# A change to a kernel

A Trainium2 kernel in raw Bass. Each change is traced through the code before it is run; then its result is given, and at the end why.

## The inputs

From the reference program:

~~~python
D_MODEL = 1024
BATCH = 1
SEQ = 256
DEPTH = 4
N_MIXERS = 3
N_MEM = 256
GRID_W = 64
HEAD_DIM = 64
ROPE_THETA = 10000.0
LN_EPS = 1e-5
RMS_EPS = 1e-6
MASK_VALUE = -1e30
FNET_GROUPS = 4
GQA_Q_HEADS = D_MODEL // HEAD_DIM
GQA_KV_HEADS = GQA_Q_HEADS // 4
Q_BLOCK = 128
DIL_PAIRS = ((128, 1), (512, 4), (2048, 16))
DIL_GROUPS = len(DIL_PAIRS)
DIL_HEADS = D_MODEL // HEAD_DIM
DIL_WIDTH = DIL_GROUPS * DIL_HEADS * HEAD_DIM
MEM_HEADS = 4
MEM_WIDTH = MEM_HEADS * HEAD_DIM
BRANCH_WIDTH = D_MODEL
INNER = BRANCH_WIDTH + MEM_WIDTH
TAIL = INNER + MEM_WIDTH
COLS_A = TAIL
COLS_B = GQA_Q_HEADS * HEAD_DIM + 2 * GQA_KV_HEADS * HEAD_DIM + TAIL
COLS_C = 3 * DIL_WIDTH + TAIL
N_LAYERS_A = (DEPTH + 2) // 3
N_LAYERS_B = (DEPTH + 1) // 3
N_LAYERS_C = DEPTH // 3
DEEPNORM_ALPHA = (2.0 * DEPTH) ** 0.25
DEEPNORM_BETA = (8.0 * DEPTH) ** -0.25
DEPTH_2 = 2
CHUNK = 128
D_MIX = D_MODEL
GMLP_HEADS = 4
GMLP_HEAD_DIM = 64
GMLP_W = GMLP_HEADS * GMLP_HEAD_DIM
SSD_HEADS = 6
def setup_inputs(seed=0):
    out = dict(first_inputs(seed))
    for name, value in second_inputs(seed + 1).items():
        if name != "x":
            out[name + "_2"] = value
    return out
def setup_inputs(seed=0):
    import zlib
    import numpy as np
    out = dict(_drawn_inputs(seed))
    spreads = {}
    factors = {'mem': 2.999,
     'w_mem_kv': 2.778,
     'q_norm_g': 8.0,
     'k_norm_g': 8.0,
     'gmlp_v_norm_g_2': 21.351,
     'gmlp_b_s_2': 8.0,
     'ssd_conv_b_2': 2.865,
     'ssd_norm_g_2': 4.023,
     'mla_q_norm_g_2': 8.0,
     'mla_kv_norm_g_2': 8.0,
     'final_norm_g_2': 22.465,
     'norm_mlp_g_2': 2.864}
    for name, (base, spread) in spreads.items():
        noise = np.random.default_rng([zlib.crc32(name.encode()), seed]).standard_normal(out[name].shape)
        drawn = base * np.exp(spread * noise) if base else spread * noise
        out[name] = __import__('jax').numpy.asarray(drawn.astype(out[name].dtype))
    for name, factor in factors.items():
        out[name] = (out[name] * factor).astype(out[name].dtype)
    return out
~~~

## The kernel

This version passes the check below. Parts that the changes do not touch are left out, as marked.

~~~python
from contextlib import ExitStack
import numpy as np
import concourse.bass as bass
from concourse import mybir
F32 = mybir.dt.float32
F32R = mybir.dt.float32r
I32 = mybir.dt.int32
ACT = mybir.ActivationFunctionType
ALU = mybir.AluOpType
AX = mybir.AxisListType
P = 128
S = 256
NB = S // P
D = 1024
KT = D // P
DH = 64
N_MEM = 256
MASKED = -1e30
BIG = 3.0e38
# ... lines 20 to 25 left out
PROBS = 4
HEADS_AHEAD = PROBS - 1
KV_HEADS = HEADS // 4
ALPHA = 8.0 ** 0.25
# ... lines 30 to 32 left out
SSD_H = 6
SSD_W = SSD_H * DH
XBC = SSD_W + 256
Q_RANK = 384
# ... lines 37 to 41 left out
C_UV, C_Z, C_XBC = 0, UV, UV + SSD_W
C_DT = C_XBC + XBC
C_CKV = C_DT + SSD_H + Q_RANK
DTQ = SSD_H + Q_RANK
KVR = KV_RANK + M_ROPE
HALF = GW // 2 + 1
RAW_SLOTS = 3
SPLIT_SLOTS = 3
# ... lines 50 to 101 left out
def build(nc, A, out):
    _, n_kept = constants()
    with ExitStack() as ctx:
# ... lines 105 to 109 left out
        h_hi = sb("h_hi", [P, KT, S], F32R)
        h_lo = sb("h_lo", [P, KT, S], F32R)
# ... lines 112 to 125 left out
        masked = sb("masked", [P, 2, 512])
        prob = sb("prob", [P, PROBS, 512])
        probT = sb("probT", [P, 2, 512])
        split_t = sb("split_t", [P, 2, 512])
# ... lines 130 to 132 left out
        bank = [ctx.enter_context(nc.psum_tensor(f"bank{i}", [P, 512], F32)) for i in range(8)]
# ... lines 134 to 136 left out
        ident = K("ident")
        class Steps:
            def __init__(self, name):
                self.sem = ctx.enter_context(nc.semaphore(name))
                self.order, self.made, self.unit = {}, 0, {}
                every.append(self)
            def at(self, key):
                return self.order.setdefault(key, len(self.order) + 1)
            def after(self, key):
                return self.sem, self.at(key)
            def next(self, key):
                self.made += 1
                assert self.at(key) == self.made, (key, self.at(key), self.made)
                self.unit[key] = len(units) - 1
                return 1
        every = []
        product_done = Steps("product_done")
        act_read = Steps("act_read")
        dve_read = Steps("dve_read")
        tiles_read = Steps("tiles_read")
        tiles_scaled = Steps("tiles_scaled")
# ... lines 158 to 162 left out
        tables_rounded = Steps("tables_rounded")
        tables_split = Steps("tables_split")
# ... lines 165 to 171 stand in the diff
        h_rounded = Steps("h_rounded")
        h_ready = Steps("h_ready")
# ... lines 174 to 220 left out
        left = {}
# ... lines 222 to 260 left out
        cqt = view(7936, NB, DTQ)
# ... lines 262 to 273 left out
        mkvT = gate[:, 4:10, :]
        conv = prob[:, :, :].rearrange("p a b -> p (a b)")[:, 0:1280].rearrange("p (t s) -> p t s", t=5)
# ... lines 276 to 281 stand in the diff
        a_neg = row[:, 652:664].rearrange("p (l h) -> p l h", l=2)
        d_skip = row[:, 664:676].rearrange("p (l h) -> p l h", l=2)
        def ln_cols(i):
            if i == 0:
                return col_a[:, 0:8], col_a[:, 8:16]
            return col_a[:, 16 + 8 * (i - 1):24 + 8 * (i - 1)], col_a[:, 48 + 8 * (i - 1):56 + 8 * (i - 1)]
        col_at, n_b = {}, 0
        for nm, n in (("mix", 8), ("mlp", 8), ("conv_w", 20), ("conv_b", 5), ("cq", 3), ("ckv", 2), ("ssd", 3), ("bs", 4)):
            col_at[nm] = (n_b, n)
            n_b += 2 * n
        assert n_b == N_COL_B
        def col(nm, l):
# ... lines 294 to 300 stand in the diff
        block = ctx.enter_context(nc.Block())
        def rows_of(w, k0, kts, c0, n):
            return w[k0:k0 + kts * P, c0:c0 + n].rearrange("(k p) n -> p k n", p=P), kts, n
        LAYERS = [("a", 0), ("b", 0), ("c", 0), ("a", 1)]
        LAYER_NAMES = [f"{k}{j}" for k, j in LAYERS] + [("d0", "mix")]
        BY_SCALAR = [(0, 0), (0, 1), (1, 1)]
# ... lines 307 to 317 left out
        C_BANK = {}
# ... lines 319 to 338 left out
        A_GATE_BANK, A_SPECTRUM_BANK = (2, 5, 1, 2, 7), (0, 4, 6, 7)
        B_PAIRS = [("m", p) for p in range(2)] + [("h", p) for p in range(8)]
        B_OUT_BANK, B_TURN_BANK = 7, (3, 6)
        B_CHUNK_BANK = ((2, 3), (0, 2), (0, 1))
# ... lines 343 to 349 left out
        def _(pe):
            def unit(source):
# ... lines 352 to 360 left out
            def hT(k, b=None):
# ... lines 362 to 378 left out
            def feature_major(key, b, source, act, reader=act_read, hidden=None, between=None):
# ... lines 380 to 384 left out
                _, kts, n = source
                tiles = n // P
                step = kts if hidden is None else 2
                for k0 in range(0, kts, step):
                    if hidden is not None:
                        pe.wait_ge(h_ready.sem, h_ready.at((hidden, k0 // 2)))
                    for m in range(tiles):
                        for k in range(k0, k0 + step):
                            i = mm3(o[:, m * S:(m + 1) * S], [a[:, k, m * P:(m + 1) * P] for a in w], act(k),
                                    k + m == 0, k == kts - 1 and m == tiles - 1)
                    if between is not None and k0 == 0:
# ... lines 396 to 402 stand in the diff
                    left[banks[b]] = reader.after(keys[b])
                o = [bank[banks[b]] for b in range(NB)]
                k0 = 0
                for s, source in enumerate(sources):
                    u, w = unit(source)
                    _, kts, n = source
                    step = kts if hidden is None else 2
                    for k2, b in [(k2, b) for k2 in range(0, kts, step) for b in range(NB)]:
                        last_unit = s == len(sources) - 1
                        for k in range(k2, k2 + step):
                            if hidden is not None and b == 0 and k % 2 == 0:
# ... lines 414 to 419 stand in the diff
                            i.then_inc(product_done.sem, product_done.next(keys[b]))
                        elif b == NB - 1:
                            i.then_inc(product_done.sem, product_done.next(("unit", u)))
                    unit_done[u] = keys[NB - 1] if last_unit and closed else ("unit", u)
                    k0 += kts
            def transposes(key, b, ins, reader, width=P):
                if b in left:
                    pe.wait_ge(*left[b])
                left[b] = reader.after(key)
# ... lines 429 to 432 left out
            def hidden_from_rows(L, b0):
                for b in range(NB):
                    for j in range(4):
                        if b == 0:
                            pe.wait_ge(rows_normal.sem, rows_normal.at((L, 0, j // 2)))
                            if b0 + j in left:
                                pe.wait_ge(*left[b0 + j])
                            left[b0 + j] = tiles_read.after((L, "zt", j))
                        elif j < 2:
                            pe.wait_ge(rows_normal_v.sem, rows_normal_v.at(L))
                        else:
                            pe.wait_ge(rows_normal.sem, rows_normal.at((L, 1, 1)))
                        for m in range(2):
                            k = 2 * j + m
                            i = nc.tensor.transpose(bank[b0 + j][:, m * S + b * P:m * S + (b + 1) * P], z[:, b, k * P:(k + 1) * P], ident)
                        if b == NB - 1:
                            i.then_inc(product_done.sem, product_done.next((L, "zt", j)))
            def turn_rows(L, b, js=range(4)):
# ... lines 451 to 457 stand in the diff
                        pe.wait_ge(*left[n_b])
                    left[n_b] = (tiles_scaled if b == 0 and j != 1 else tiles_read).after((L, "zt", b, j))
# ... lines 460 to 465 stand in the diff
                    if banks[b] in left:
                        pe.wait_ge(*left[banks[b]])
                    left[banks[b]] = reader.after(keys[b])
                    for kh in range(2):
# ... lines 470 to 472 left out
                        for k in range(4):
                            if k % 2 == 0:
                                pe.wait_ge(h_ready.sem, h_ready.at((L, b, 2 * kh + k // 2)))
                            m = mm3(bank[banks[b]][:, :], hT(4 * kh + k, b), (hi[:, k, :], lo[:, k, :]), kh + k == 0, kh == 1 and k == 3)
                        if kh == 1:
                            m.then_inc(product_done.sem, product_done.next(keys[b]))
                            unit_done[u] = keys[b]
                        elif b == 1:
                            m.then_inc(product_done.sem, product_done.next(("unit", u)))
# ... lines 482 to 484 left out
            def stream_tiles(L, added, n):
                for j in (2 * n, 2 * n + 1):
                    if 4 + j in left:
                        pe.wait_ge(*left[4 + j])
                    left[4 + j] = tiles_read.after((L, "zt", j))
                    for b in range(NB):
                        pe.wait_ge(dve_read.sem, dve_read.at((*added, n, b)))
                        for m in range(2):
                            k = 2 * j + m
                            i = nc.tensor.transpose(bank[4 + j][:, m * S + b * P:m * S + (b + 1) * P], x[:, b, k * P:(k + 1) * P], ident)
                    i.then_inc(product_done.sem, product_done.next((L, "zt", j)))
            def residual(L, n, bs=range(NB)):
# ... lines 497 to 510 stand in the diff
                for b in bs:
                    for k in range(kts):
# ... lines 513 to 520 stand in the diff
                        m.then_inc(product_done.sem, product_done.next(("unit", u)))
                unit_done[u] = (L, "wo", n, NB - 1) if k0 == 4 else ("unit", u)
            pe.wait_ge(ident_loaded, 16)
# ... lines 524 to 545 left out
            for li, (kind, j) in enumerate(LAYERS):
# ... lines 547 to 554 left out
                if kind == "a":
                    w = A["w_in_a"][j]
                    def spectrum():
# ... lines 558 to 560 left out
                        for g, b in [(g, b) for g in range(4) for b in range(NB)] if j == 0 else [(g, b) for b in range(NB) for g in range(4)]:
                            n_b = f1_bank(j, g, b)
# ... lines 563 to 637 left out
                    gate_product(2)
                    tokens(3)
# ... lines 640 to 645 stand in the diff
                    residual(L, 1)
                    out_unit(L, li, 1, 8, 2)
                    out_unit(L, li, 1, 0, 4)
                elif kind == "b":
                    w = A["w_in_b"][0]
                    def half_chunk(c, kh):
                        banks = B_CHUNK_BANK[c]
                        u, (hi, lo) = unit(rows_of(w, kh * 512, 4, c * 512, 512))
                        for b in range(NB):
                            if kh == 0:
                                if banks[b] in left:
                                    pe.wait_ge(*left[banks[b]])
# ... lines 658 to 663 left out
                                m.then_inc(product_done.sem, product_done.next(("unit", u)))
# ... lines 665 to 794 left out
                                m.then_inc(product_done.sem, product_done.next(("unit", u)))
# ... lines 796 to 810 left out
                                m.then_inc(product_done.sem, product_done.next(("unit", u)))
# ... lines 812 to 827 left out
                                    pe.wait_ge(act_read.sem, act_read.at((L, "xt", p // 2, g, t)))
# ... lines 829 to 947 left out
                if li < len(LAYERS) - 1:
                    for b in range(NB):
# ... lines 950 to 985 stand in the diff
                    u, ws = open_unit[L, nm, kh]
                    for b in bs:
# ... lines 988 to 991 left out
                        if kh == 1:
                            i.then_inc(product_done.sem, product_done.next((L, nm, b)))
                        elif b == NB - 1:
                            i.then_inc(product_done.sem, product_done.next(("unit", u)))
# ... lines 996 to 1005 left out
                        pe.wait_ge(row_scales.sem, row_scales.at(((L, "mix"), b)))
# ... lines 1007 to 1012 left out
                        pe.wait_ge(latent_normal.sem, latent_normal.at((L, "cq" if t < 2 else "ck", b)))
# ... lines 1014 to 1124 left out
                def turned(p):
                    for h in (2 * p, 2 * p + 1):
                        pe.wait_ge(probs_normal.sem, probs_normal.at((L, h)))
                        transposes((L, "t", h), MLA_TURN_BANK[h % 2], [prob[:, h % PROBS, k * P:(k + 1) * P] for k in range(3)], act_read)
# ... lines 1129 to 1143 left out
                def mix_out(n, kh, bs=range(NB)):
# ... lines 1145 to 1153 left out
                    for k, b in steps:
# ... lines 1155 to 1160 left out
                        if kh == 1 and k == 3:
                            i.then_inc(product_done.sem, product_done.next((L, "wo", n, b)))
                        elif k == 3 and b == NB - 1:
                            i.then_inc(product_done.sem, product_done.next(("unit", u)))
                    unit_done[u] = (L, "wo", n, NB - 1) if kh == 1 else ("unit", u)
# ... lines 1166 to 1172 stand in the diff
                turn_latents(0)
                turn_latents(1)
# ... lines 1175 to 1220 left out
                def up(e):
                    for u in range(2):
                        feature_major((L, "up", e, u), (2 * e + u) % 4,
                                      rows_of(A["mlp_w1_2"][l], 0, KT, (2 * e + u) * 256, 256), hT,
                                      hidden=(L, "mlp") if e + u == 0 else None,
                                      between=(lambda: stream_tiles((L, "mlp"), (L, "wo"), 1)) if e + u == 0 else None)
# ... lines 1227 to 1298 left out
        def _(act):
# ... lines 1300 to 1305 left out
            def round_weights(key, ahead=SPLIT_SLOTS):
                for u in range(w_rounded.made, min(N_UNITS, product_done.unit[key] + 1 + ahead)):
                    round_unit(u)
            def evac(key, dst, src, func=ACT.Copy, scale=1.0, bias=0.0, ahead=SPLIT_SLOTS):
                round_weights(key, ahead)
                act.wait_ge(product_done.sem, product_done.at(key))
                args = {} if func == ACT.Copy else {"bias": bias}
                nc.scalar.activation(dst, src, func, scale=scale, **args).then_inc(act_read.sem, act_read.next(key))
            def flat2(a):
                return a.rearrange("p a b -> p (a b)")
            def hidden_hi(L, nxt, tiles, tiles_there):
                for j in range(4):
                    act.wait_ge(tiles_there.sem, tiles_there.at((L, "zt", j)))
                    nc.scalar.activation(flat2(h_hi[:, 2 * j:2 * j + 2, :]), tiles[:, j % 2, :], ACT.Copy)\
                        .then_inc(h_rounded.sem, h_rounded.next((nxt, j)))
# ... lines 1321 to 1323 left out
                act.wait_ge(there.sem, there.made if there is tiles_scaled else there.at((L, "zt", b, j)))
                nc.scalar.activation(h_hi[:, 2 * j:2 * j + 2, b * P:(b + 1) * P], tile_slot(j), ACT.Copy).then_inc(h_rounded.sem, h_rounded.next((nxt, b, j)))
            def normal_rows(L, b, n):
                act.wait_ge(row_stats.sem, row_stats.at((L, b)))
                nc.scalar.activation(z[:, b, n * 512:(n + 1) * 512], bank[2 * n + b][:, :], ACT.Identity,
                                     scale=S_(8 + b, 1), bias=S_(10 + b, 1)).then_inc(rows_normal.sem, rows_normal.next((L, b, n)))
# ... lines 1330 to 1335 left out
                    act.wait_ge(product_done.sem, product_done.at((L, "zt", 0, j)))
# ... lines 1337 to 1340 left out
                    ins.then_inc(tiles_scaled.sem, tiles_scaled.next((L, "zt", 0, j)))
# ... lines 1342 to 1365 left out
            for li, (kind, j) in enumerate(LAYERS):
# ... lines 1367 to 1479 left out
                else:
# ... lines 1481 to 1566 left out
                    nc.scalar.activation(flat2(gate[:, 8:10, :]), flat2(gate[:, 8:10, :]), ACT.Silu).then_inc(gate_ready.sem, gate_ready.next((L, "early")))
# ... lines 1568 to 1572 left out
                    nc.scalar.activation(flat2(gate[:, 4:6, :]), bank[2][:, :], ACT.Silu).then_inc(gate_read.sem, gate_read.next((L, "gate", 2)))
# ... lines 1574 to 1578 left out
                        pair_scaled(q)
                        if q == C_TAIL + 1:
                            gate_raw(3, 2)
# ... lines 1582 to 1594 stand in the diff
                    act.wait_ge(square_sum.sem, square_sum.made)
                nc.scalar.activation(squares, a, ACT.Square, accum_out=total).then_inc(square_sum.sem, square_sum.next(key))
            def half_squares(L, key, b, n):
                cols = slice(n * 512, (n + 1) * 512)
                row_squares(z[:, b, cols], x[:, b, cols], S_(2 * b + n, 1), (L, key, b, n))
# ... lines 1600 to 1610 stand in the diff
                else:
                    round_weights(("d0", "dn", 1, 0), SPLIT_SLOTS - 1)
                    hidden_hi((L, "mix"), (L, "mix"), split_t, tiles_read)
# ... lines 1614 to 1618 left out
                def half_chunk_read(nm, b, dst, src, func, scale=1.0):
                    evac((L, nm, b), dst, src, func, scale=scale, ahead=2 + b)
# ... lines 1621 to 1623 left out
                def pair_exp(p):
                    for h in (2 * p, 2 * p + 1):
# ... lines 1626 to 1628 left out
                        for b, (c0, c1) in enumerate(((0, P), (P, P + S))):
# ... lines 1630 to 1633 left out
                            nc.scalar.activation(prob[:, h % PROBS, c0:c1], masked[:, h % 2, c0:c1], ACT.Exp, scale=-1.0,
                                                        bias=S_(16 + 4 * (h % PROBS) + b, 1), accum_out=S_(32 + 4 * (h % PROBS) + b, 1)).then_inc(exp_done.sem, exp_done.next((L, h, b)))
# ... lines 1636 to 1647 left out
                def latent_squares(nm, a, c0, n, s0):
                    for b in range(NB):
                        act.wait_ge(act_read.sem, act_read.at((L, nm, b)))
# ... lines 1651 to 1657 stand in the diff
                for b in range(NB):
                    half_chunk_read("ck", b, ckt[:, b, :], bank[CK_BANK[b]][:, 0:KVR], ACT.Identity, S_(8 + b, 1))
# ... lines 1660 to 1668 left out
                for n in range(2):
                    for b in range(NB):
# ... lines 1671 to 1674 left out
                        nc.scalar.activation(kvtok[:, b, n * 384:(n + 1) * 384].rearrange("p (h d) -> p h d", h=3)[:, :, DH:P], o[:, :, DH:P], ACT.Copy).then_inc(act_read.sem, act_read.next(key))
# ... lines 1676 to 1709 left out
                act.wait_ge(product_done.sem, product_done.at((L, "at")))
                nc.scalar.activation(flat2(r_hi[:, 0:2, :]), bank[GATING_BANK][:, :], ACT.Copy).then_inc(split_hi.sem, split_hi.next((L, "at")))
# ... lines 1712 to 1727 left out
                        act.wait_ge(dve_read.sem, dve_read.at((L, "wo", n, b)))
# ... lines 1729 to 1749 left out
        def _(dve):
            v = nc.vector
            def weights(key, ahead=SPLIT_SLOTS - 1):
                for u in range(w_split.made, min(N_UNITS, product_done.unit[key] + 1 + ahead)):
                    _, kts, n = units[u]
                    s, m = u % SPLIT_SLOTS, kts * n
                    dve.wait_ge(w_rounded.sem, w_rounded.at(u))
                    v.tensor_tensor(w_lo[:, s, 0:m], w_raw[:, u % RAW_SLOTS, 0:m], w_hi[:, s, 0:m].bitcast(F32), ALU.subtract)\
                        .then_inc(w_split.sem, w_split.next(u))
            def product(key, ahead=SPLIT_SLOTS - 1):
                weights(key, ahead)
                dve.wait_ge(product_done.sem, product_done.at(key))
            def link(ins):
                ins.then_inc(vector_step.sem, vector_step.next(vector_step.made))
                dve.wait_ge(vector_step.sem, vector_step.made)
# ... lines 1765 to 1770 left out
            MUL, ADD, SUB = ALU.mult, ALU.add, ALU.subtract
# ... lines 1772 to 1778 left out
            def flat2(a):
                return a.rearrange("p a b -> p (a b)")
# ... lines 1781 to 1819 stand in the diff
                return split_t[:, j // 2, j % 2 * 256:j % 2 * 256 + 256].rearrange("p (m s) -> p m s", m=2)
            def hidden_halves(L, nxt, gain, shift):
                def half_lo(b, j):
                    pair, cols = slice(2 * j, 2 * j + 2), slice(b * P, (b + 1) * P)
                    dve.wait_ge(h_rounded.sem, h_rounded.at((nxt, b, j)))
                    v.tensor_tensor(h_lo[:, pair, cols], tile_slot(j), h_hi[:, pair, cols].bitcast(F32), SUB).then_inc(h_ready.sem, h_ready.next((nxt, b, j)))
                def scaled(b, j):
# ... lines 1827 to 1830 left out
                    ins.then_inc(tiles_read.sem, tiles_read.next((L, "zt", b, j)))
                out_stats(L, 0, 0, SPLIT_SLOTS - 1)
# ... lines 1833 to 1839 stand in the diff
                half_lo(0, 1)
                out_stats(L, 1, 1, 1)
# ... lines 1842 to 1845 left out
                for j in range(5):
                    if j < 4:
                        dve.wait_ge(h_ready.sem, h_ready.at((nxt, 0, j)))
                        scaled(1, j)
                    if j:
                        dve.wait_ge(tiles_read.sem, tiles_read.at((L, "zt", 1, j - 1)))
                        half_lo(1, j - 1)
                dve.wait_ge(h_ready.sem, h_ready.made)
# ... lines 1854 to 1860 left out
            def row_norm(L, b, factor=1.0):
                mean, var = S_(152 + 2 * b, 1), S_(153 + 2 * b, 1)
                link(v.bn_aggr(S_(152 + 2 * b, 2), S_(128 + 12 * b, 12)))
                ts(S_(4 + b, 1), var, 2.0 ** 26, 1e-5 / factor ** 2 * 2.0 ** 26, MUL, ADD)
                link(rsqrt_col(S_(8 + b, 1), S_(4 + b, 1), S_(6 + b, 1)))
                v.scalar_tensor_tensor(S_(10 + b, 1), mean, -1.0, S_(8 + b, 1), MUL, MUL).then_inc(row_stats.sem, row_stats.next((L, b)))
            def out_stats(L, n, b, ahead):
                product((L, "wo", n, b), ahead)
                link(v.bn_stats(S_(128 + 12 * b + 6 * n, 6), bank[2 * n + b][:, :]))
            def normal_half(L, src):
                v.tensor_scalar(z[:, 1, 0:512], src, S_(154, 1), S_(9, 1), SUB, MUL).then_inc(rows_normal_v.sem, rows_normal_v.next(L))
            def gated(L, j, key, src, parts=range(3), ahead=SPLIT_SLOTS - 1):
                t, pair = split_t[:, 0, :], slice(2 * j, 2 * j + 2)
# ... lines 1874 to 1906 left out
            for li, (kind, j) in enumerate(LAYERS):
# ... lines 1908 to 2120 left out
                        if q == C_TAIL + 1:
                            heads_out(2, (L, "ao", 2))
                    heads_out(3, (L, "ao", 3))
# ... lines 2124 to 2137 stand in the diff
                ins = v.tensor_tensor(xx, xx, o[:, :], ADD) if factor is None else v.scalar_tensor_tensor(xx, o[:, :], factor, xx, MUL, ADD)
                ins.then_inc(dve_read.sem, dve_read.next(key))
            def rms(L, key, b):
# ... lines 2141 to 2146 left out
            for l in range(2):
# ... lines 2148 to 2150 left out
                def latent(i, nm, a, c0, n):
                    for b in range(NB):
                        dve.wait_ge(square_sum.sem, square_sum.at((L, nm, b)))
# ... lines 2154 to 2161 left out
                        dve.wait_ge(act_read.sem, act_read.at((L, "cq", b)))
# ... lines 2163 to 2315 left out
                        ins = v.scalar_tensor_tensor(uu, og[:, k, :, :], col("bs", l)[:, k:k + 1], uu, ADD, MUL)
# ... lines 2317 to 2358 left out
                    rms(L, "mix", b).then_inc(row_scales.sem, row_scales.next(((L, "mix"), b)))
# ... lines 2360 to 2415 left out
                def tile_scaled(j):
                    product(((L, "mlp"), "zt", j), SPLIT_SLOTS - 1 if j < 2 else 1)
                    if j >= 2:
                        dve.wait_ge(h_ready.sem, h_ready.at(((L, "mlp"), j - 2)))
                    for m in range(2):
                        k = 2 * j + m
                        ins = v.tensor_scalar(split_t[:, j % 2, m * S:(m + 1) * S], bank[4 + j][:, m * S:(m + 1) * S], col("mlp", l)[:, k:k + 1], None, MUL)
                    ins.then_inc(tiles_read.sem, tiles_read.next(((L, "mlp"), "zt", j)))
# ... lines 2424 to 2480 left out
~~~

## The check

Each version is built for the chip and then run in the instruction-level simulator with its race detector on. The run must end, and the outputs must be finite and agree with the reference within bounds. A version can fail by a data race, a semaphore race, a deadlock, NaN or inf, wrong values, a read of memory that it has not written, or a refusal by the build. The simulator fills memory that was never written with NaN and refuses most reads of bytes that still belong to an earlier tile.

## Change 1, to the kernel above

~~~diff
--- before.py
+++ after.py
@@ -165,7 +165,6 @@
         a_exp = Steps("a_exp")
         row_stats = Steps("row_stats")
         row_scales = Steps("row_scales")
-        tiles_gained = Steps("tiles_gained")
         xbc_scaled = Steps("xbc_scaled")
         rows_normal = Steps("rows_normal")
         rows_normal_v = Steps("rows_normal_v")
@@ -276,6 +275,8 @@
         gf = gate[:, 0:4, :].rearrange("p a b -> p (a b)")
         def S_(at, n):
             return stat[:, at:at + n]
+        def tile_place(j):
+            return (split_t if j < 2 else masked)[:, j % 2, :]
         q_gain, k_gain = row[:, 0:DH], row[:, DH:2 * DH]
         gv = row[:, 2 * DH:2 * DH + 512].rearrange("p (l n) -> p l n", l=2)
         dt_bias = row[:, 640:652].rearrange("p (l h) -> p l h", l=2)
@@ -294,7 +295,8 @@
             at, n = col_at[nm]
             return col_b[:, at + l * n:at + (l + 1) * n]
         ROW_A_DMAS, ROW_B_DMAS = 4, 8 + 6
-        CQ_BANK, CK_BANK, XBC_BANK, RMS_BANK, LATENT_BANK = (4, 5), (6, 7), (0, 1, 2), 3, (4, 5, 6)
+        CQ_BANKS = ((1, 2), (4, 5))
+        CK_BANK, XBC_BANK, RMS_BANK, LATENT_BANK = (6, 7), (0, 1, 2), 3, (4, 5, 6)
         CUM_BANK, QB_BANK, RC_BANK, KV_BANK, Z_BANK = 7, (3, 4, 5, 0), (1, 2, 6), (3, 4, 5, 0), (7, 3)
         XS_BANK, CB_BANK, WST_BANK, UV_BANK, ST_BANK, YD_BANK, YO_BANK = (4, 5), 0, 6, (1, 2), 4, (5, 0), 4
         QT_BANK, KT_BANK, GATING_BANK, MIXER_BANK, HEAD_BANK, MLA_TURN_BANK = (7, 6, 7), (3, 0, 3), 0, (1, 2), (3, 6), (6, 7)
@@ -396,7 +398,7 @@
                         between()
                 i.then_inc(product_done.sem, product_done.next(key))
                 unit_done[u] = key
-            def token_major(keys, banks, sources, act, reader=act_read, hidden=None, opened=True, closed=True):
+            def token_major(keys, banks, sources, act, reader=act_read, hidden=None, opened=True, closed=True, between=None):
                 for b in range(NB):
                     if opened and banks[b] in left:
                         pe.wait_ge(*left[banks[b]])
@@ -414,6 +416,8 @@
                                 pe.wait_ge(h_ready.sem, h_ready.at((hidden, (k0 + k) // 2)))
                             i = mm3(o[b][:, 0:n], act(k0 + k, b), [a[:, k, :] for a in w],
                                     opened and s == 0 and k == 0, closed and last_unit and k == kts - 1)
+                        if between is not None and b == NB - 1 and (k0 + k2) // 2 < 2:
+                            between((k0 + k2) // 2)
                         if k2 + step < kts:
                             continue
                         if last_unit and closed:
@@ -451,7 +455,7 @@
                 for j in js:
                     n_b = 4 + j
                     if b == 0 and j >= 2:
-                        pe.wait_ge(rows_normal_v.sem, rows_normal_v.at(L))
+                        pe.wait_ge(rows_normal_v.sem, rows_normal_v.at((L, 0)))
                     else:
                         pe.wait_ge(rows_normal.sem, rows_normal.at((L, b, j // 2)))
                     if n_b in left:
@@ -460,6 +464,29 @@
                     for k in (2 * j, 2 * j + 1):
                         i = nc.tensor.transpose(bank[n_b][:, k % 2 * P:(k % 2 + 1) * P], z[:, b, k * P:(k + 1) * P], ident)
                     i.then_inc(product_done.sem, product_done.next((L, "zt", b, j)))
+            def turn_last(L, b, js):
+                for j in js:
+                    if (b, j // 2) in ((0, 1), (1, 0)):
+                        pe.wait_ge(rows_normal_v.sem, rows_normal_v.at((L, b)))
+                    else:
+                        pe.wait_ge(rows_normal.sem, rows_normal.at((L, b, j // 2)))
+                    if b == 0:
+                        if 4 + j in left:
+                            pe.wait_ge(*left[4 + j])
+                        left[4 + j] = tiles_scaled.after((L, "zt", j))
+                    for m in range(2):
+                        k = 2 * j + m
+                        i = nc.tensor.transpose(bank[4 + j][:, m * S + b * P:m * S + (b + 1) * P], z[:, b, k * P:(k + 1) * P], ident)
+                    if b == 1:
+                        i.then_inc(product_done.sem, product_done.next((L, "zt", j)))
+            def turn_x(L, j):
+                pe.wait_ge(tiles_read.sem, tiles_read.at((L, "zt", j)))
+                pe.wait_ge(tiles_scaled.sem, tiles_scaled.at((L, "zt", j)))
+                left[4 + j] = act_read.after(("x", j))
+                for b in range(NB):
+                    for m in range(2):
+                        i = nc.tensor.transpose(bank[4 + j][:, b * S + m * P:b * S + (m + 1) * P], tile_place(j)[:, m * S + b * P:m * S + (b + 1) * P], ident)
+                i.then_inc(product_done.sem, product_done.next(("x", j)))
             def chunk_by_halves(before, L, keys, banks, sources, reader):
                 opened = []
                 for b in range(NB):
@@ -497,14 +524,16 @@
                 for b in bs:
                     if 2 * n + b in left:
                         pe.wait_ge(*left[2 * n + b])
-                    if (n, b) == ((0, 1) if L == LAYER_NAMES[len(LAYERS) - 1] else (1, 0)):
-                        left[2 * n + b] = rows_normal_v.after(L)
+                    if (n, b) == (1, 0):
+                        left[2 * n + b] = rows_normal_v.after((L, 0))
+                    elif (n, b) == (0, 1) and L == LAYER_NAMES[len(LAYERS) - 1]:
+                        left[2 * n + b] = rows_normal_v.after((L, 1))
                     else:
                         left[2 * n + b] = rows_normal.after((L, b, n))
                     for j in range(4):
                         for part, h_part in enumerate(hT(4 * n + j, b)):
                             nc.tensor.matmul(bank[2 * n + b][:, j * P:(j + 1) * P], h_part, ident_r[:], start=j + part == 0, stop=False)
-            def out_unit(L, i, n, k0, kts, bs=range(NB), turned=False):
+            def out_unit(L, i, n, k0, kts, bs=range(NB), turned=None):
                 if bs[0] == 0:
                     open_unit[L, n, k0] = unit(rows_of(A["w_out"][i], k0 * P, kts, n * 512, 512))
                 u, w = open_unit[L, n, k0]
@@ -513,8 +542,8 @@
                         if n == 0 and b == 0 and k % 2 == 0:
                             pe.wait_ge(r_ready.sem, r_ready.at((L, (k0 + k) // 2)))
                         m = mm3(bank[2 * n + b][:, :], rT(k0 + k, b), [a[:, k, :] for a in w], False, k0 + k == 7)
-                        if turned and k == 1:
-                            turn_rows(L, 0, (0, 1))
+                        if turned is not None and k == 1:
+                            turned(L, 0, (0, 1))
                     if k0 == 4:
                         m.then_inc(product_done.sem, product_done.next((L, "wo", n, b)))
                     elif b == NB - 1:
@@ -640,6 +669,7 @@
                     gate_product(3)
                     for of in (4, 0, 1, 2, 3):
                         r_ready.at((L, of))
+                    rows_normal_v.at((L, 0))
                     residual(L, 0)
                     out_unit(L, li, 0, 8, 2)
                     out_unit(L, li, 0, 0, 4)
@@ -950,36 +980,25 @@
                         for j in range(4):
                             h_ready.at((LAYER_NAMES[li + 1], b, j))
                     for n, b in ((0, 0), (1, 0), (0, 1), (1, 1)):
-                        out_unit(L, li, n, 4, 4, (b,), (n, b) == (1, 1))
+                        out_unit(L, li, n, 4, 4, (b,), turn_rows if (n, b) == (1, 1) else None)
                     turn_rows(L, 0, (2, 3))
                 else:
-                    for n in range(2):
-                        out_unit(L, li, n, 4, 4)
-                    hidden_from_rows(L, 4)
+                    for n, b in ((0, 0), (1, 0), (0, 1), (1, 1)):
+                        out_unit(L, li, n, 4, 4, (b,), turn_last if (n, b) == (1, 1) else None)
+                    turn_last(L, 0, (2, 3))
+                    turn_last(L, 1, range(4))
             for j in range(4):
-                pe.wait_ge(tiles_read.sem, tiles_read.at((L, "zt", j)))
-                n = j // 2
-                for b in range(NB):
-                    n_b = 2 * b + n
-                    if j % 2 == 0:
-                        if n_b in left:
-                            pe.wait_ge(*left[n_b])
-                        left[n_b] = act_read.after(("x", b, n))
-                    for m in range(2):
-                        k = 2 * (j % 2) + m
-                        i = nc.tensor.transpose(bank[n_b][:, k * P:(k + 1) * P], split_t[:, j % 2, m * S + b * P:m * S + (b + 1) * P], ident)
-                    if j % 2 == 1:
-                        i.then_inc(product_done.sem, product_done.next(("x", b, n)))
-                    elif b == NB - 1:
-                        i.then_inc(product_done.sem, product_done.next(("xt", j)))
+                act_read.at(("x", j))
+            for j in range(2):
+                turn_x(LAYER_NAMES[len(LAYERS) - 1], j)
             for l in range(2):
                 L = f"d{l}"
                 w = A["w_in_2"][l]
                 if l == 1:
                     for n in range(2):
                         stream_tiles((L, "mix"), ("d0", "dn"), n)
-                def proj(nm, banks, c0, n, hidden=None):
-                    token_major([(L, nm, b) for b in range(NB)], banks, [rows_of(w, kh * 512, 4, c0, n) for kh in range(2)], hT, hidden=hidden)
+                def proj(nm, banks, c0, n, hidden=None, between=None):
+                    token_major([(L, nm, b) for b in range(NB)], banks, [rows_of(w, kh * 512, 4, c0, n) for kh in range(2)], hT, hidden=hidden, between=between)
                 def proj_half(nm, banks, c0, n, kh, bs=range(NB)):
                     if bs[0] == 0:
                         open_unit[L, nm, kh] = unit(rows_of(w, kh * 512, 4, c0, n))
@@ -1166,7 +1185,8 @@
                 for c in range(NB):
                     for g in range(2):
                         decay_ready.at((L, c, g))
-                proj("cq", CQ_BANK, C_DT, DTQ, hidden=(L, "mix"))
+                proj("cq", CQ_BANKS[l], C_DT, DTQ, hidden=(L, "mix"),
+                     between=(lambda pair: turn_x(LAYER_NAMES[len(LAYERS) - 1], 2 + pair)) if l == 0 else None)
                 proj("ck", CK_BANK, C_CKV, KVR)
                 channels(0, 256)
                 row_broadcast()
@@ -1582,13 +1602,24 @@
                     pair_turned(C_TAIL + 3)
                     act.wait_ge(gate_read.sem, gate_read.at((L, "gate", 3)))
                     nc.scalar.activation(flat2(gate[:, 6:8, :]), flat2(gate[:, 6:8, :]), ACT.Silu).then_inc(gate_ready.sem, gate_ready.next((L, "late")))
-                round_weights((L, "wo", 1, 0), 1 if li < len(LAYERS) - 1 else SPLIT_SLOTS - 1)
+                round_weights((L, "wo", 1, 0), 1)
                 if li < len(LAYERS) - 1:
                     hidden_halves_hi(L, LAYER_NAMES[li + 1], *ln_cols(li + 1))
                 else:
-                    for b, n in BY_SCALAR:
-                        normal_rows(L, b, n)
-                    hidden_hi(L, LAYER_NAMES[li + 1], masked, tiles_gained)
+                    normal_rows(L, 0, 0)
+                    round_weights((L, "wo", 1, 1), SPLIT_SLOTS - 1)
+                    normal_rows(L, 1, 1)
+                    gain, shift = ln_cols(li + 1)
+                    for j in range(4):
+                        k = 2 * j + 1
+                        act.wait_ge(product_done.sem, product_done.at((L, "zt", j)))
+                        nc.scalar.activation(tile_place(j)[:, S:].rearrange("p (c b a) -> p a b c", a=4, b=4), bank[4 + j][:, S:].rearrange("p (a b c) -> p a b c", a=4, b=4),
+                                             ACT.Identity, scale=gain[:, k:k + 1], bias=shift[:, k:k + 1]).then_inc(tiles_scaled.sem, tiles_scaled.next((L, "zt", j)))
+                        act.wait_ge(tiles_read.sem, tiles_read.at((L, "zt", j)))
+                        act.wait_ge(tiles_scaled.sem, tiles_scaled.at((L, "zt", j)))
+                        for m in range(2):
+                            ins = nc.scalar.activation(h_hi[:, 2 * j + m, :], tile_place(j)[:, m * S:(m + 1) * S], ACT.Copy, scale=col("mix", 0)[:, 2 * j + m:2 * j + m + 1])
+                        ins.then_inc(h_rounded.sem, h_rounded.next((LAYER_NAMES[li + 1], j)))
                 round_weights((L, "wo", 1, 1))
             def row_squares(squares, a, total, key):
                 if square_sum.made:
@@ -1600,11 +1631,12 @@
             for l in range(2):
                 L = f"d{l}"
                 if l == 0:
-                    for n in range(2):
-                        for b in range(NB):
-                            evac(("x", b, n), x[:, b, n * 512:(n + 1) * 512], bank[2 * b + n][:, :])
-                            act.wait_ge(act_read.sem, act_read.at(("x", b, n)))
-                            half_squares(L, "mix", b, n)
+                    for j in range(4):
+                        evac(("x", j), x[:, :, j * S:(j + 1) * S], bank[4 + j][:, :].rearrange("p (b n) -> p b n", b=NB), ahead=2)
+                        if j % 2:
+                            act.wait_ge(act_read.sem, act_read.at(("x", j)))
+                            for b in range(NB):
+                                half_squares(L, "mix", b, j // 2)
                     round_weights((L, "cq", 0), 2)
                     act.wait_ge(rows_b_loaded, 16 * ROW_B_DMAS)
                     nc.scalar.activation(row[:, 652:664], row[:, 652:664], ACT.Exp).then_inc(a_exp.sem, a_exp.next(0))
@@ -1651,7 +1683,7 @@
                         row_squares(split_t[:, 1, 0:n], a[:, b, c0:c0 + n], S_(44 + s0 + b, 1), (L, nm, b))
                 for b in range(NB):
                     act.wait_ge(row_scales.sem, row_scales.at(((L, "mix"), b)))
-                    half_chunk_read("cq", b, cqt[:, b, :], bank[CQ_BANK[b]][:, 0:DTQ], ACT.Identity, S_(8 + b, 1))
+                    half_chunk_read("cq", b, cqt[:, b, :], bank[CQ_BANKS[l][b]][:, 0:DTQ], ACT.Identity, S_(8 + b, 1))
                 latent_squares("cq", cqt, SSD_H, Q_RANK, 0)
                 act.wait_ge(steps_in.sem, steps_in.at((L, "e")))
                 nc.scalar.activation(S_(88, 12), S_(76, 12), ACT.Exp).then_inc(exp_small.sem, exp_small.next((L, "e")))
@@ -1781,39 +1813,25 @@
             def split(hi, lo, value):
                 link(v.tensor_copy(hi, value))
                 return v.tensor_tensor(lo, value, hi.bitcast(F32), SUB)
-            def split_hidden(L, nxt, b0, gain, shift, natural=False, js=range(4), next_gain=None):
-                tiles = split_t if next_gain is None else masked
+            def split_hidden(L, nxt, b0, gain, shift, js=range(4)):
                 for j in range(js[0], js[-1] + 2):
                     if j in js:
                         product((L, "zt", j))
                         if j >= 2:
                             dve.wait_ge(h_ready.sem, h_ready.at((nxt, j - 2)))
-                        if next_gain is not None and j >= 2:
-                            product(("xt", 0) if j == 2 else ("x", 1, 0))
-                        t = split_t[:, j % 2, :]
                         for m in range(2):
                             k = 2 * j + m
-                            src, dst = bank[b0 + j][:, m * S:(m + 1) * S], t[:, m * S:(m + 1) * S]
-                            if natural:
-                                src = src.rearrange("p (a b c) -> p a b c", a=4, b=4)
-                                dst = dst.rearrange("p (c b a) -> p a b c", a=4, b=4)
+                            src, dst = bank[b0 + j][:, m * S:(m + 1) * S], split_t[:, j % 2, m * S:(m + 1) * S]
                             if shift is None:
                                 ins = v.tensor_scalar(dst, src, gain[:, k:k + 1], None, MUL)
                             else:
                                 ins = v.tensor_scalar(dst, src, gain[:, k:k + 1], shift[:, k:k + 1], MUL, ADD)
                         ins.then_inc(tiles_read.sem, tiles_read.next((L, "zt", j)))
-                        if next_gain is not None:
-                            dve.wait_ge(tiles_read.sem, tiles_read.made)
-                            for m in range(2):
-                                half = slice(m * S, (m + 1) * S)
-                                ins = v.tensor_scalar(masked[:, j % 2, half], t[:, half], next_gain[:, 2 * j + m:2 * j + m + 1], None, MUL)
-                            ins.then_inc(tiles_gained.sem, tiles_gained.next((L, "zt", j)))
                     if j - 1 in js:
                         pair = slice(2 * j - 2, 2 * j)
-                        there = tiles_read if next_gain is None else tiles_gained
-                        dve.wait_ge(there.sem, there.at((L, "zt", j - 1)))
+                        dve.wait_ge(tiles_read.sem, tiles_read.at((L, "zt", j - 1)))
                         dve.wait_ge(h_rounded.sem, h_rounded.at((nxt, j - 1)))
-                        v.tensor_tensor(flat2(h_lo[:, pair, :]), tiles[:, (j - 1) % 2, :], flat2(h_hi[:, pair, :]).bitcast(F32), SUB)\
+                        v.tensor_tensor(flat2(h_lo[:, pair, :]), split_t[:, (j - 1) % 2, :], flat2(h_hi[:, pair, :]).bitcast(F32), SUB)\
                             .then_inc(h_ready.sem, h_ready.next((nxt, j - 1)))
                 dve.wait_ge(h_ready.sem, h_ready.made)
             def tile_slot(j):
@@ -1833,7 +1851,7 @@
                 out_stats(L, 1, 0, 1)
                 row_norm(L, 0, factor=ALPHA)
                 dve.wait_ge(row_stats.sem, row_stats.at((L, 0)))
-                v.tensor_scalar(z[:, 0, 512:], bank[2][:, :], S_(152, 1), S_(8, 1), SUB, MUL).then_inc(rows_normal_v.sem, rows_normal_v.next(L))
+                v.tensor_scalar(z[:, 0, 512:], bank[2][:, :], S_(152, 1), S_(8, 1), SUB, MUL).then_inc(rows_normal_v.sem, rows_normal_v.next((L, 0)))
                 out_stats(L, 0, 1, 1)
                 scaled(0, 1)
                 half_lo(0, 0)
@@ -2124,14 +2142,31 @@
                 if li < len(LAYERS) - 1:
                     hidden_halves(L, LAYER_NAMES[li + 1], *ln_cols(li + 1))
                 else:
-                    for n in range(2):
-                        for b in range(NB):
-                            out_stats(L, n, b, SPLIT_SLOTS - 1)
-                            if n == 1:
-                                row_norm(L, b, factor=ALPHA)
-                    normal_half(L, bank[1][:, :])
+                    out_stats(L, 0, 0, SPLIT_SLOTS - 1)
+                    out_stats(L, 1, 0, 1)
+                    row_norm(L, 0, factor=ALPHA)
+                    dve.wait_ge(row_stats.sem, row_stats.at((L, 0)))
+                    v.tensor_scalar(z[:, 0, 512:], bank[2][:, :], S_(152, 1), S_(8, 1), SUB, MUL).then_inc(rows_normal_v.sem, rows_normal_v.next((L, 0)))
+                    out_stats(L, 0, 1, 1)
+                    out_stats(L, 1, 1, 1)
+                    row_norm(L, 1, factor=ALPHA)
+                    dve.wait_ge(row_stats.sem, row_stats.at((L, 1)))
+                    v.tensor_scalar(z[:, 1, 0:512], bank[1][:, :], S_(154, 1), S_(9, 1), SUB, MUL).then_inc(rows_normal_v.sem, rows_normal_v.next((L, 1)))
                     dve.wait_ge(act_read.sem, act_read.at(("cols", "b")))
-                    split_hidden(L, LAYER_NAMES[li + 1], 4, *ln_cols(li + 1), natural=True, next_gain=col("mix", 0))
+                    gain, shift = ln_cols(li + 1)
+                    for j in range(5):
+                        if j < 4:
+                            product((L, "zt", j), 1)
+                            v.tensor_scalar(tile_place(j)[:, 0:S].rearrange("p (c b a) -> p a b c", a=4, b=4), bank[4 + j][:, 0:S].rearrange("p (a b c) -> p a b c", a=4, b=4),
+                                            gain[:, 2 * j:2 * j + 1], shift[:, 2 * j:2 * j + 1], MUL, ADD).then_inc(tiles_read.sem, tiles_read.next((L, "zt", j)))
+                        if j:
+                            dve.wait_ge(h_rounded.sem, h_rounded.at((LAYER_NAMES[li + 1], j - 1)))
+                            for m in range(2):
+                                k = 2 * j - 2 + m
+                                ins = v.scalar_tensor_tensor(h_lo[:, k, :], tile_place(j - 1)[:, m * S:(m + 1) * S], col("mix", 0)[:, k:k + 1], h_hi[:, k, :].bitcast(F32), MUL, SUB)
+                            ins.then_inc(h_ready.sem, h_ready.next((LAYER_NAMES[li + 1], j - 1)))
+                        if j == 2:
+                            weights((L, "wo", 1, 1), SPLIT_SLOTS - 1)
             def add_rows(key, n, b, o, factor=None):
                 product(key)
                 xx = x[:, b, n * 512:(n + 1) * 512]
~~~

### Trace

1. The hunks in order.
- `tiles_gained` goes. `tile_place(j)` names four places: split_t 0 and 1, masked 0 and 1.
- `CQ_BANK` becomes `CQ_BANKS`: (1, 2) for l=0, (4, 5) for l=1.
- `token_major` gains `between`.
- `rows_normal_v` keys become `(L, b)`.
- `turn_last` and `turn_x` are new, on banks 4 to 7.
- `residual` and `out_unit` change the reader per bank and take a turning function.
- The kind "a" branch pre-registers `rows_normal_v.at((L, 0))`.
- The last layer runs `w_out` in the order (0,0), (1,0), (0,1), (1,1).
- The x transposes move to banks 4+j, the last two inside "cq".
- ScalarE scales the odd feature tile and VectorE the even one. ScalarE forms `h_hi` and VectorE `h_lo`, with the mix gain applied in those instructions.
- x is read out by j, and its squares are taken after odd j.

2. Do the step counters keep their order? For the last layer, PE registers `rows_normal_v` (L,0) through the new line. `residual(L, 0)` then registers `rows_normal` (L,0,0) and, for (n,b)=(0,1), `rows_normal_v` (L,1). `residual(L, 1)` adds (L,0) again and `rows_normal` (L,1,1). VectorE produces (L,0) then (L,1), and ScalarE runs `normal_rows(L, 0, 0)` then `(L, 1, 1)`. Layer a0 registers (L,0) alone, which its `hidden_halves` makes. These orders agree.

3. `tiles_scaled` is registered in `turn_last` for b=0: j=0,1, then 2,3. ScalarE increments it for j=0..3. `tiles_read` is registered by `turn_x` for 0 and 1 before "cq" and for 2 and 3 inside it; VectorE produces 0..3. The printed lines between show no other `tiles_read` call. `act_read.at(("x", j))` is registered before the cq keys, so x0..x3 come first, matching ScalarE.

4. When does `between` run? For cq, hidden is set, so step is 2. Source 0 has k0=0 and k2=0,2, giving (k0+k2)//2 = 0 and 1 at b=1. Source 1 starts at 4, giving 2 and 3, so it is not called. `turn_x` therefore runs for j=2 and 3 once each. For l=1 `between` is None. The product order is x0, x1, x2, x3, then the first cq unit.

5. Weight slots are the likely deadlock. Number the last layer's out units u0..u5; u4 and u5 are the k0=4 halves for n=0 and n=1, both open until (0,1) and (1,1) finish. cq takes u6 and u7. ScalarE's `round_weights((L, "wo", 1, 0), 1)` reaches u6, whose slot was u3's, finished earlier. After `normal_rows(L, 0, 0)`, the call for (1,1) with 2 ahead reaches u7, which needs u4, finished by product (0,1). That product does not need `turn_last`.

6. PE stops inside (1,1) after k=1 for `turn_last(L, 0, (0, 1))`, which needs `rows_normal` (L,0,0). ScalarE issues that before rounding u7, so no cycle forms. VectorE's `out_stats(L, 0, 0, 2)` splits through u6, already rounded before ScalarE waits for statistics. At j=2 it splits u7. ScalarE's final `round_weights` reaches u8, after u5. The old `product(("x", 1, 0))` also reached only u7 on VectorE, so the next layer starts from the same split count.

7. Can PE write a bank still being read? `turn_last` waits on `left[4 + j]` and stores only `tiles_scaled`, while VectorE reads the other half. The next writer is `turn_x`, which waits on both `tiles_read` and `tiles_scaled`. It then leaves `act_read` for x j, so ck's banks 6 and 7 wait for x2 and x3. cq's banks 1 and 2 wait for `rows_normal_v` (L,1) and (L,0), which are the readers of z[:,1,0:512] and z[:,0,512:]. Those waits match.

8. Are the tile and `h` values ordered? VectorE writes columns 0:S and ScalarE S:, with the same permutation as the removed `natural`. ScalarE waits for `tiles_read` and its own `tiles_scaled` before reading the whole tile for `h_hi`. VectorE waits for `h_rounded`, which carries both halves back to it. `scalar_tensor_tensor` computes tile × gain − h_hi, the same low part as before. The old `h_hi` was read by `residual` on PE, before the zt products.

9. Is the gain in `col_b` present when ScalarE uses it? `h_hi` follows the wait on `tiles_read`, and VectorE raises that only after `act_read.at(("cols", "b"))`. The removed slot waits on `h_ready` j−2 are not needed, since four distinct places serve four j.

10. Who next overwrites split_t or masked while `turn_x` reads them? The printed ScalarE writer, `latent_squares`, comes after all x read-outs, which wait for the x products. VectorE's mix `rms` rests on the square sums, after x3.

11. The x layout: `turn_x` writes bank columns b*S+m*P from tile columns m*S+b*P. Read out as `(b n)` into x[:, :, j*S:(j+1)*S], feature 2j+m lands at its column. At j=1 and 3 the wait covers both read-outs of that half before the squares. The write into z follows the zt products that read it.

12. Operands: ACT Identity with [P,1] scale and bias, and ACT Copy with a [P,1] scale and no bias, fit the ACTIVATE form that the Trainium skill's ScalarE page gives. The rearranged views have three free dims. `scalar_tensor_tensor` takes SBUF inputs starting at partition 0.

13. The sharp question is bank 4+j. ScalarE's `bank[4 + j][:, S:]` and VectorE's `bank[4 + j][:, 0:S]` both follow only the zt product, so both engines may read one bank at once. The Trainium skill's PSUM page says such a read pair collides on silicon, even on disjoint columns. Nothing printed orders them. The check here is the simulator with its race detector. The two reads touch disjoint bytes and neither writes, so an ordinary hazard test finds no conflict. Whether a bank test counts two reads is not settled by the printed lines, and this stays open.

14. Weighing: counters, weight slots, reuse of banks 1, 2 and 4 to 7, and the layouts all close. The one fault candidate is the paired read of step 13, a danger on the chip and a possible report of a bank conflict (B) in the check. The riskiest new write is `turn_x` over bank 4+j, closed by its waits on `tiles_read` and `tiles_scaled`. The forecast is a pass, with real doubt left on the shared bank.

Verdict before the run: it passes the check (chance of passing: 60 in 100).

### Result

The version failed with a data race.

~~~text
PsumBankConflict: PSUM bank conflict (core 0): Activation READ(bank4) and the earlier DVE READ(bank4) both use PSUM bank 4, partitions 0-31, and nothing orders them: the earlier instruction is DVE instruction #785 and engine Activation is only synchronized with DVE instructions through #784.
Prior Instruction I-12769 : DVE TensorScalarPtr wait:S[product_done]>=370 out=[dt.float32@split_t_set:[[1024, 128], [1, 4], [4, 4], [16, 16]]] in=[dt.float32@bank4_set:[[512, 128], [1, 256]], dt.float32@col_a_set+40:[[80, 128], [1, 1]], dt.float32@col_a_set+72:[[80, 128], [1, 1]]] op0=AluOpType.mult reverse0=False op1=AluOpType.add reverse1=False apply_transpose=False is_tensor_scalar_addr=False is_scalar_tensor_tensor=False is_tensor_tensor_scan=False negate_second_output=False  update:S[tiles_read]++1
Current Instruction I-10260 : ACT Activation wait:S[product_done]>=370 out=[dt.float32@split_t_set+256:[[1024, 128], [1, 4], [4, 4], [16, 16]]] in=[dt.float32@bank4_set+256:[[512, 128], [1, 256]], dt.float32@col_a_set+73:[[80, 128], [1, 1]], dt.float32@col_a_set+41:[[80, 128], [1, 1]], 0] func=ActivationFunctionType.Identity  update:S[tiles_scaled]++1
~~~

## Trying a fix

Step 13 named this pair: DVE #785, `TensorScalarPtr` on bank4 columns 0:256, and ScalarE's Activation on columns 256:512, both held only by `product_done` >= 370. ScalarE must wait for `tiles_read` before its bank read; every j has the same slip.

~~~diff
--- before.py
+++ after.py
@@ -1614,7 +1614,7 @@
                         k = 2 * j + 1
                         act.wait_ge(product_done.sem, product_done.at((L, "zt", j)))
+                        act.wait_ge(tiles_read.sem, tiles_read.at((L, "zt", j)))
                         nc.scalar.activation(tile_place(j)[:, S:].rearrange("p (c b a) -> p a b c", a=4, b=4), bank[4 + j][:, S:].rearrange("p (a b c) -> p a b c", a=4, b=4),
                                              ACT.Identity, scale=gain[:, k:k + 1], bias=shift[:, k:k + 1]).then_inc(tiles_scaled.sem, tiles_scaled.next((L, "zt", j)))
-                        act.wait_ge(tiles_read.sem, tiles_read.at((L, "zt", j)))
                         act.wait_ge(tiles_scaled.sem, tiles_scaled.at((L, "zt", j)))
                         for m in range(2):
~~~

For each j, VectorE's read now completes before ScalarE reads the same bank. VectorE raises `tiles_read` j before waiting for `h_rounded` j-1, so the moved wait closes no cycle, and no count changes. `turn_x` still waits for both readers. The remaining risk is a second fault hidden behind this one, such as reuse of split_t or masked in left-out lines; the printed waits make that less likely. Chance of passing: 80 in 100.

The patched version failed with a data race.

~~~text
PsumBankConflict: PSUM bank conflict (core 0): Activation READ(bank7) and the earlier PE WRITE(bank7) both use PSUM bank 7, partitions 0-31, and nothing orders them: the earlier instruction is PE instruction #3890 and engine Activation is only synchronized with PE instructions through #3886. Two engines may not access one 2048-byte PSUM bank within the same 32-partition quadrant at the same time, reads included and whether or not their bytes overlap (here partitions 0-127 on PE and 0-127 on Activation): the bank is one single-ported RAM per partition and the hardware does not arbitrate. On trn2 the NEFF runs to completion and NRT reports TRAINIUM_NC_ERROR_TYPE_PSUM_COLLISION (NRT_EXEC_COMPLETED_WITH_ERR, code 1004), a colliding read can return corrupted data and a colliding Activation or DVE write is mostly dropped; measured for every pairing of a PE write, an Activation read or write and a DVE read or write in one block, clean across quadrants and across banks. Order the two with a semaphore wait, or put them on different banks. (neuron-cc's scheduler fences such pairs, in a pass co
~~~

### A second try, on top of the first

The bank4 fault is gone, so the first cause and patch held; a second fault that it hid now shows. The message, cut at its end, has ScalarE reading bank7 while synchronized with PE only through #3886, not #3890. In `token_major`, `between` runs before the unit's `then_inc`. At k2=2, b=1, `turn_x` issues four transposes into bank 7, #3887 to #3890, and numbers x3 first. Then `i`, the preceding matmul #3886, gets its increment, numbered last but executed first. It therefore fills the count that `evac(("x", 3), ...)` awaits. Step 4 put x3 before the unit. The increment must be numbered before `between` runs. `feature_major` and `out_unit` reassign their instruction after their callbacks, so they lack the slip.

~~~diff
--- before.py
+++ after.py
@@ -417,12 +417,10 @@
                             i = mm3(o[b][:, 0:n], act(k0 + k, b), [a[:, k, :] for a in w],
                                     opened and s == 0 and k == 0, closed and last_unit and k == kts - 1)
+                        if k2 + step >= kts and last_unit and closed:
+                            i.then_inc(product_done.sem, product_done.next(keys[b]))
+                        elif k2 + step >= kts and b == NB - 1:
+                            i.then_inc(product_done.sem, product_done.next(("unit", u)))
                         if between is not None and b == NB - 1 and (k0 + k2) // 2 < 2:
                             between((k0 + k2) // 2)
-                        if k2 + step < kts:
-                            continue
-                        if last_unit and closed:
-                            i.then_inc(product_done.sem, product_done.next(keys[b]))
-                        elif b == NB - 1:
-                            i.then_inc(product_done.sem, product_done.next(("unit", u)))
                     unit_done[u] = keys[NB - 1] if last_unit and closed else ("unit", u)
                     k0 += kts
~~~

Program order and count order now agree: x2, the first cq unit, x3. ScalarE's wait for x3 then reaches the last transpose into bank 7. Other calls of `token_major` keep their increments on the same matmuls. The weight unit recorded for x3 is unchanged, so rounding ahead should not close a cycle. The remaining risk is a later fault in left-out lines, such as reuse of split_t or masked. Chance of passing: 84 in 100.

The patched version passed the check.

The run confirms the cure for both: ScalarE's bank read follows VectorE's, and the unit's increment is counted before x3's. For the first, the order added is only what the bank rule asks. Given up is the overlap of the two scalings within one j; the split of each tile between engines stays. The patched version was not run on a chip.

## Why change 1 failed

The Trainium skill's PSUM page decides the first fault: different engines on one bank and 32-partition quadrant collide, read against read and disjoint columns included. Before the change `split_hidden` read these banks on VectorE alone, and ScalarE read `masked`.

For the second, a wait for a key's count vouches for that key only if no increment numbered later can execute before the ones that the wait counts. Before, no callback stood ahead of that `then_inc`.

This kernel on a chip: not run.

The trace in hindsight. Step 13 found the exact pair and cited the page, then left the point open: "neither writes, so an ordinary hazard test finds no conflict". That holds only for a byte test. The page names reads against reads, so the two identical product waits pointed to this failure before the run. Step 14 then ranked an unordered collision below a pass.

Step 7 is true of the `turn_x` writes it checks, which wait for both readers. It never asked whether those readers are ordered with each other. Its phrase "the readers of z[:,1,0:512] and z[:,0,512:]" is a slip: those instructions read banks 1 and 2 and write z.

Step 4 is wrong about "x3, then the first cq unit" as an order of execution: that is only the order of numbering. Comparing the order of the `next` calls with the order of issue would have shown it from printed lines alone. Step 10's x read-outs, "which wait for the x products", rest on that count, so its claim fails for x3. Step 14 is wrong for the same reason that the counters close and that the paired read is the one fault candidate. The second run bore this out, and the patched version passed once the two orders agreed.

To carry over. When a change lets two engines use one PSUM bank, check that something orders their accesses in each quadrant that they share, even if both are reads of disjoint columns; waiting on the same matmul orders neither against the other. When it puts new increments on a shared semaphore, as a callback in a loop does, check that no increment numbered after a key that is waited for can execute before that key's own.
